# A change to a kernel

A Trainium2 kernel in Tile. Each change is traced through the code before it is run; then its result is given, and at the end why.

## The inputs

From the reference program:

~~~python
D_MODEL = 1024
BATCH = 1
SEQ = 512
DEPTH = 2
N_EVEN = (DEPTH + 1) // 2
N_ODD = DEPTH // 2
GLA_HEADS = 4
GLA_DK = 64
GLA_DV = 128
GLA_GATE_RANK = 16
GLA_GATE_TAU = 16.0
GLA_CHUNK = 64
DSA_HEADS = 4
DSA_HEAD_DIM = 128
IDX_HEADS = 8
IDX_DIM = 64
DSA_TOPK = 256
POOL_WINDOWS = (2, 4, 8, 16)
POOL_GROUPS = 4
POOL_CH = 128
SB_HEADS = 4
SB_HEAD_DIM = 128
BLOCK_Q = 128
ROPE_THETA = 10000.0
NORM_EPS = 1e-6
D_FF = ((8 * D_MODEL + 3 * 256 - 1) // (3 * 256)) * 256
AB_SPLITS = (GLA_HEADS * GLA_DK, GLA_HEADS * GLA_DK, GLA_HEADS * GLA_DV, GLA_GATE_RANK,
             GLA_HEADS * GLA_DV,
             DSA_HEADS * DSA_HEAD_DIM, DSA_HEADS * DSA_HEAD_DIM, DSA_HEADS * DSA_HEAD_DIM,
             IDX_HEADS * IDX_DIM, IDX_DIM, IDX_HEADS)
AB_IN = sum(AB_SPLITS)
D_MIX_AB = GLA_HEADS * GLA_DV + DSA_HEADS * DSA_HEAD_DIM
CD_SPLITS = (POOL_GROUPS * POOL_CH, SB_HEADS * SB_HEAD_DIM, SB_HEADS * SB_HEAD_DIM,
             SB_HEADS * SB_HEAD_DIM)
~~~

The reference program's inputs, by name, type and shape:

~~~text
x: float32 [1, 512, 1024]
c: float32 [1, 1024]
positions: int32 [1, 512]
ada_w: float32 [2, 1024, 6144]
ada_b: float32 [2, 6144]
mix_norm: float32 [2, 1024]
ffn_norm: float32 [2, 1024]
ffn_w1: float32 [2, 1024, 5632]
ffn_w2: float32 [2, 2816, 1024]
ab_w_in: float32 [1, 1024, 3672]
gla_gate_up: float32 [1, 16, 256]
gla_gate_b: float32 [1, 256]
gla_out_norm: float32 [1, 128]
dsa_q_norm: float32 [1, 128]
dsa_k_norm: float32 [1, 128]
ab_w_out: float32 [1, 1024, 1024]
cd_w_in: float32 [1, 1024, 2048]
pool_w: float32 [1, 4, 128, 128]
pool_scale: float32 [1, 512]
sb_q_norm: float32 [1, 128]
sb_k_norm: float32 [1, 128]
cd_w_out: float32 [1, 1024, 1024]
~~~

## The kernel

This version passes the check below. Parts that the changes do not touch are left out, as marked.

~~~python
import math
import numpy as np
import concourse.bass as bass
import concourse.tile as tile
from concourse import mybir
from concourse._compat import with_exitstack
F32 = mybir.dt.float32
F32R = mybir.dt.float32r
BF16 = mybir.dt.bfloat16
I32 = mybir.dt.int32
AF = mybir.ActivationFunctionType
ALU = mybir.AluOpType
PSUM = bass.MemoryType.PSUM
P = 128
T = 512
D = 1024
KD = D // P
NTB = T // P
FF = 2816
NF = FF // P
# ... lines 21 to 28 left out
def _consts():
    parts = []
    def add(name, a):
        a = np.broadcast_to(np.asarray(a, np.float32), (P, np.asarray(a).shape[-1]))
        KC[name] = (sum(q.shape[1] for q in parts), a.shape[1])
        parts.append(a)
# ... lines 35 to 40 left out
    col = q[i % 32] * np.where(i % 64 < 32, -1.0, 1.0)
    add("fcol", col[:, None])
# ... lines 43 to 53 left out
_KC = _consts()
_KA = ("ident", "ones", "addmask", "topmask", "gmask", "strict", "tri")
@with_exitstack
def trunk(ctx, tc, x, c, positions, ada_w, ada_b, ffn_w1, ffn_w2, ab_w_in, gla_gate_up,
          dsa_q_norm, dsa_k_norm, ab_w_out, cd_w_in, pool_w, cd_w_out, prm, w0, kc, out):
    nc = tc.nc
    act = nc.scalar.activation
    V = nc.vector
    G = nc.gpsimd
# ... lines 63 to 69 stand in the diff
    heap = ctx.enter_context(tc.tile_pool(name="heap", bufs=HEAP))
    tiny = ctx.enter_context(tc.tile_pool(name="tiny", bufs=8))
    pp = ctx.enter_context(tc.tile_pool(name="pp", bufs=8, space=PSUM))
    ET = mybir.EngineType
    MANUAL = {ET.PE, ET.Activation, ET.DVE, ET.Pool}
    ctx.enter_context(tc.manual_schedule(engines={ET.PE}))
    uid = [0]
    def nm(s):
        uid[0] += 1
        return f"{s}_{uid[0]}"
    def slot(dt=F32, w=512, name="s"):
        return heap.tile([P, w], dt, tag="s", name=nm(name))
    def bank(name="b"):
# ... lines 83 to 88 stand in the diff
        return (wp.tile([P, w], F32R, tag="whi", name=nm("whi")),
                wp.tile([P, w], F32R, tag="wlo", name=nm("wlo")))
    lo_eng = [nc.vector]
    def split(hi, lo, src):
        act(hi, src, AF.Copy)
        lo_eng[0].tensor_tensor(lo, src, hi, op=ALU.subtract)
    def mm3(ps, ah, al, bh, bl, first, last):
        mm(ps, ah, bh, start=first, stop=False)
        mm(ps, ah, bl, start=False, stop=False)
        mm(ps, al, bh, start=False, stop=last)
    def mm3_late(ps, ops):
        n = len(ops)
        for i, (ah, al, bh, bl, w_is_a) in enumerate(ops):
            mm(ps, ah, bh, start=i == 0, stop=False)
            mm(ps, *((ah, bl) if w_is_a else (al, bh)), start=False, stop=False)
        for i, (ah, al, bh, bl, w_is_a) in enumerate(ops):
            mm(ps, *((al, bh) if w_is_a else (ah, bl)), start=False, stop=i == n - 1)
    cond = const.tile([P, 8], F32, name="cond")
    craw = const.tile([P, 8], F32, name="craw")
    nc.scalar.dma_start(craw, c[0].rearrange("(p j) -> p j", j=8))
    cond2 = const.tile([P, 16], F32, name="cond2")
    kt = const.tile([P, kc.shape[1]], F32, name="kt")
    K0 = 2 * P + 66
    nc.scalar.dma_start(kt[:, 0:K0], kc[:, 0:K0])
# ... lines 113 to 115 left out
    def K(name):
        o, w = KC[name]
        return kt[:, o:o + w]
# ... lines 119 to 121 left out
    G.memset(idle, 0.0)
    nhalf = const.tile([P, 8], F32, name="nhalf")
    G.memset(nhalf, -0.5)
    act(cond, craw, AF.Silu)
    condz = const.tile([P, 8, 32], F32, name="condz")
    G.memset(condz, 0.0)
    V.tensor_copy(condz[:, :, 0:1], cond.unsqueeze(2))
# ... lines 129 to 131 left out
    act(cond2, craw2, AF.Silu)
    xh = [[None, None] for _ in range(NTB)]
    def load_x(eng):
        for tb in range(NTB):
            for n in range(2):
                xh[tb][n] = slot(name="x")
                eng.dma_start(xh[tb][n], x[0, tb * P:(tb + 1) * P, n * 512:(n + 1) * 512])
# ... lines 139 to 149 left out
    def sincos(ang, sin_out, cos_out, shape3=None):
        w = ang.shape[-1]
        k = slot(w=w, name="rk")
        V.tensor_scalar(k, ang, 1.0 / (2 * math.pi), MAGIC, ALU.mult, ALU.add)
        yield
        V.tensor_scalar(k, k, -MAGIC, None, ALU.add)
        yield
        for cc in (C1, C2, C3):
            V.scalar_tensor_tensor(ang, k, -cc, ang, ALU.mult, ALU.add)
            yield
        V.tensor_scalar(ang, ang, LIM, -LIM, ALU.min, ALU.max)
        act(sin_out, ang, AF.Sin)
# ... lines 162 to 184 stand in the diff
            mm(ps[32 * g:32 * g + 32, :], condz[:, j, :], rows[j], start=j < 4, stop=j >= 4)
    def ada_strip(l, s, acc2, lag):
        src = ada_w[l].rearrange("(p j) n -> p j n", j=8)
# ... lines 188 to 200 stand in the diff
        ps = bank("ac")
        for k in range(8):
            mm(ps[:, k:k + 1], acc2[k // 4][:, (k % 4) * P:(k % 4 + 1) * P], ones[:, 0:1],
               start=True, stop=True)
        V.tensor_tensor(adaT[:, l, s * 8:s * 8 + 8], ps[:, 0:8],
                        prmT[:, l * 48 + s * 8:l * 48 + s * 8 + 8], op=ALU.add)
    def ada_amul(l, which):
# ... lines 208 to 254 stand in the diff
            mm(ps[:, 2 * k:2 * k + 2], acc2[k // 4][:, (k % 4) * P:(k % 4 + 1) * P], K("sel"),
               start=True, stop=True)
        at = slice(s0 * 8, s0 * 8 + 16)
        V.tensor_tensor(adaT[:, l, at].rearrange("p (v k) -> p k v", v=2),
                        ps[:, 0:16].rearrange("p (k v) -> p k v", v=2),
# ... lines 260 to 289 stand in the diff
            ps = bank("gb")
            for i in range(2):
                mm(ps, onesr, acc2[n][i], start=i == 0, stop=i == 1)
            act(g[:, n * 512:(n + 1) * 512], ps, AF.Copy)
        return g
    def rstd(dst, src, n, inv):
        G.tensor_scalar(dst, src, inv, EPS, ALU.mult, ALU.add)
        G.tensor_tensor(dst, dst, nhalf[:, 0:n], op=ALU.pow)
    def norm_tb(tb):
        ss = small(2, "ss")
        for n in range(2):
            junk = slot(BF16, name="junk")
            act(junk, xh[tb][n], AF.Square, accum_out=ss[:, n:n + 1])
        r = small(1, "r")
        G.tensor_tensor(r, ss[:, 0:1], ss[:, 1:2], op=ALU.add)
        rstd(r, r, 1, 1.0 / D)
        xn = [slot(name="xn"), slot(name="xn")]
        for n in range(2):
            V.tensor_scalar(xn[n], xh[tb][n], r, None, ALU.mult)
        return xn
    class H:
        pass
    def new_h():
# ... lines 313 to 325 stand in the diff
        lo = h.lo[k // 2][:, k % 2, t0:t0 + w]
        if hi_act:
            act(hi, h32, AF.Copy)
        else:
            V.tensor_copy(hi, h32)
        V.tensor_tensor(lo, h32, hi, op=ALU.subtract)
    def hT(h, k, a, b):
        return h.hi[k // 2][:, k % 2, a:b], h.lo[k // 2][:, k % 2, a:b]
    def load_cols(w, c0, n):
        rt = raw_tile()
        r3 = rt[:, 0:8 * n].rearrange("p (k n) -> p k n", k=8)
        nc.sync.dma_start(r3, w.rearrange("(k p) n -> p k n", p=P)[:, :, c0:c0 + n])
        return r3
    def cols_tile(r3, j):
        hi, lo = whl()
        h3 = hi.rearrange("p (k n) -> p k n", k=8)
        l3 = lo.rearrange("p (k n) -> p k n", k=8)
        split(h3, l3, r3[:, :, j * P:(j + 1) * P])
        return h3, l3
    def load_rows(w, k0, nk, c0, n):
        rt = raw_tile()
        r3 = rt[:, 0:nk * n].rearrange("p (k n) -> p k n", k=nk)
        nc.sync.dma_start(r3, w[k0 * P:(k0 + nk) * P, c0:c0 + n].rearrange("(k p) n -> p k n", p=P))
        return r3
    def f1(ps, w3, h, a, b, M=P, late=False):
        if late:
            mm3_late(ps, [(w3[0][:, k, 0:M], w3[1][:, k, 0:M]) + hT(h, k, a, b) + (True,) for k in range(KD)])
            return
        for k in range(KD):
            hh, hl = hT(h, k, a, b)
            mm3(ps, w3[0][:, k, 0:M], w3[1][:, k, 0:M], hh, hl, k == 0, k == KD - 1)
    def f1_pair(w, c0, h):
        r3 = load_cols(w, c0, 256)
        res = []
        for j in range(2):
            w3 = cols_tile(r3, j)
            ps = bank("f1")
            f1(ps, w3, h, 0, T, late=True)
            res.append(ps)
            yield ps
    def f2_weights(w, c0):
        ws = []
        for q in range(2):
            r3 = load_rows(w, 4 * q, 4, c0, 512)
            for j in range(2):
                hi, lo = whl()
                split(hi.rearrange("p (k n) -> p k n", k=2), lo.rearrange("p (k n) -> p k n", k=2),
                      r3[:, 2 * j:2 * j + 2, :])
                ws.append((hi, lo))
        return ws
    def f2_mm(ps, ws, h, tb, k0, k1):
        for k in range(k0, k1):
            hh, hl = hT(h, k, tb * P, (tb + 1) * P)
            hi, lo = ws[k // 2]
            s = slice((k % 2) * 512, (k % 2 + 1) * 512)
            mm3(ps, hh, hl, hi[:, s], lo[:, s], k == 0, k == KD - 1)
    def f2(w, c0, h, done):
        ws = f2_weights(w, c0)
        for half in range(2):
            tbs = (2 * half, 2 * half + 1)
            pss = [bank("f2") for _ in tbs]
# ... lines 387 to 406 left out
    def residual(tb, n, ps, g):
        tmp = slot(name="res")
        V.tensor_tensor(tmp, ps, g[:, n * 512:(n + 1) * 512], op=ALU.mult)
        V.tensor_tensor(xh[tb][n], xh[tb][n], tmp, op=ALU.add)
    def out_weights(w, half):
        ws = []
        for q in range(2):
            r3 = load_rows(w, 4 * half + 2 * q, 2, 0, D)
            for j in range(2):
                hi, lo = whl()
                split(hi, lo, r3[:, j, :])
                ws.append((hi, lo))
        return ws
    def out_mm(ws, mix, tb, n):
        ps = bank("op")
        for k in range(4):
            s = slice(n * 512, (n + 1) * 512)
            mh, ml = mix.at(k, tb)
            mm3(ps, mh, ml, ws[k][0][:, s], ws[k][1][:, s], k == 0, k == 3)
        return ps
    class Mix:
# ... lines 428 to 430 left out
        def put(self, i):
            if self.t[i] is None:
                self.t[i] = (slot(F32R, name="mixhi"), slot(F32R, name="mixlo"))
            return self.t[i]
        def at(self, k, tb):
            i, j = (tb, k) if self.by_tb else (k, tb)
            return tuple(q[:, j * P:(j + 1) * P] for q in self.t[i])
    def run(main, *sides, keep=()):
        live = [iter(g) for g in sides]
        for _ in main:
            live = [g for g in live if next(g, "end") != "end"]
            for g in keep:
                next(g, None)
        while live:
            live = [g for g in live if next(g, "end") != "end"]
    def delay(g, n):
        for _ in range(n):
            yield
        yield from g
    def times(g, n):
        g = iter(g)
        while True:
            for _ in range(n):
                if next(g, "end") == "end":
                    return
            yield
    def chain(*gens):
        for g in gens:
            yield from g
# ... lines 460 to 463 left out
    rows = {}
    ws0 = [None] * KD
    def st_ada(s_, n):
        src = ada_w[0].rearrange("(p j) n -> p j n", j=8)
        c0 = s_ * D + n * 512
        rows[s_, n] = []
        for q in range(2):
            if n == 0 or (s_, q) == (0, 1):
                for j in range(4 * q, 4 * q + 4):
                    r_ = slot(name="ar")
# ... lines 474 to 483 stand in the diff
        nc.sync.dma_start(wt[1], w0[k * P:(k + 1) * P, 512:624])
        ws0[k] = wt
    load_x(nc.sync)
    st_ada(1, 0)
    st_ada(0, 0)
    for k in range(4):
        st_w(k)
    st_ada(1, 1)
# ... lines 492 to 494 left out
    nc.sync.dma_start(kt[:, K0:], kc[:, K0:])
    wbank = bank("wm")
    def warm(n):
        for _ in range(n):
            mm(wbank, idle[:, 0:P], idle, start=True, stop=True)
    def st_row(s_, n):
        ps = bank("ad")
        ada_mm(ps, rows[s_, n], 0, 8)
        acc = slot(name="acc")
        act(acc, ps, AF.Copy)
        return acc
    def st_cols(n, accs):
        ps = bank("adac")
        for k in range(4):
            for s_ in range(2):
                mm(ps[:, s_ * 4 + k:s_ * 4 + k + 1], accs[s_][:, k * P:(k + 1) * P], ones[:, 0:1],
                   start=True, stop=True)
        ks = slice(4 * n, 4 * n + 4)
# ... lines 513 to 519 left out
    def st_tp(k):
        tp = bank("tp")
        for tb in range(NTB):
            st_tp1(tp, k, tb)
        return tp
    def st_h(k, tp):
        h32 = slot(name="h32")
        act(h32, tp, AF.Identity, scale=amul[:, 0, 0, k:k + 1], bias=adaT[:, 0, k:k + 1])
        hh, hl = hT(h0, k, 0, T)
        V.tensor_copy(hh, h32)
        V.tensor_tensor(hl, h32, hh, op=ALU.subtract)
    def st_w_split(k):
        wa, wb = ws0[k]
        whi, wlo = whl()
        act(whi[:, 0:512], wa, AF.Copy)
        act(whi[:, 512:624], wb, AF.Copy)
        V.tensor_tensor(wlo[:, 0:512], wa, whi[:, 0:512], op=ALU.subtract)
        V.tensor_tensor(wlo[:, 512:624], wb, whi[:, 512:624], op=ALU.subtract)
        return whi, wlo
    acc_ps = []
    def st_mm(k, w):
        whi, wlo = w
        if not acc_ps:
            acc_ps.extend(bank("ko") for _ in range(5))
        hh, hl = hT(h0, k, 0, T)
        tiles = [(acc_ps[i][0:112 if i == 4 else P], slice(i * P, 624 if i == 4 else (i + 1) * P))
                 for i in (4, 0, 1, 2, 3)]
        for ps, c in tiles:
            mm(ps, whi[:, c], hh, start=k == 0, stop=False)
            mm(ps, wlo[:, c], hh, start=False, stop=False)
        for ps, c in tiles:
# ... lines 551 to 572 left out
    for tb in range(NTB):
        for k in range(4):
            st_tp1(tps[k], k, tb)
    for _ in rot_gen():
# ... lines 577 to 623 left out
        V.tensor_tensor(t, acc_ps[i], cosT, op=ALU.mult)
        V.tensor_tensor(t, t, sq, op=ALU.add)
        iqr.append(t)
    iqs = []
    def iq_split(i):
        t = iqr[i]
        for e in range(2):
            a, b = slice(64 * e, 64 * e + 64), slice(64 - 64 * e, 128 - 64 * e)
            s2 = slot(F32R, name="iqs")
# ... lines 633 to 647 left out
        for tb in range(NTB):
# ... lines 649 to 704 left out
    def topk():
        for tb in (1, 2, 3):
            n = P * (tb + 1)
            acc = slot(w=n, name="isc")
# ... lines 709 to 723 left out
    def select():
        rounds = [(tb, r) for r in range(16) for tb in (3, 2, 1)]
        for i, (tb, r) in enumerate(rounds):
            acc = iscore[tb - 1]
# ... lines 728 to 738 left out
        for ps in f1_pair(w_ab, 256, h0):
# ... lines 740 to 745 left out
        for p, ps in enumerate(kps):
# ... lines 747 to 751 left out
        for p, ps in enumerate(f1_pair(w_ab, 0, h0)):
# ... lines 753 to 778 left out
    def head_rstd(raw, dst):
        ss = small(4, "hss")
# ... lines 781 to 834 left out
    def gla_state():
# ... lines 836 to 850 left out
        gst.append(slot(name="gst").rearrange("p (c q n) -> p c q n", c=2, q=2))
        for tb in range(NTB):
# ... lines 853 to 866 left out
            for cch in range(2):
# ... lines 868 to 870 left out
                for p in range(2):
                    dst = gst[n // 2][:, n % 2, p, :]
# ... lines 873 to 878 left out
    def gla_out():
# ... lines 880 to 889 left out
        def sB(tb):
            y = slot(name="gy")
            ss = small(4, "gss")
# ... lines 893 to 921 left out
        def sC(tb):
# ... lines 923 to 926 left out
            hi, lo = mixA.put(tb)
# ... lines 928 to 939 left out
    def dsa():
        units = [(tb, hh) for tb in range(NTB) for hh in range(4)]
        stt = {}
        def s1(u):
# ... lines 944 to 960 left out
        def s2(u):
# ... lines 962 to 970 left out
        def s3(u):
# ... lines 972 to 977 left out
            hi, lo = (q[:, hh * P:(hh + 1) * P] for q in mixB.put(tb))
# ... lines 979 to 991 left out
    ada0 = {}
    sst = small_stuff()
    for s_ in (2, 3, 4):
        ada0[s_] = []
    ad = delay(chain(*(ada_strip(0, s_, ada0[s_], 1) for s_ in (2, 3, 4))), 2)
# ... lines 997 to 1006 left out
        delay(gla_state(), 7), delay(gla_out(), 8), keep=(ad,))
    lo_eng[0] = nc.vector
    g = gatep.tile([P, D], F32, tag="g", name=nm("gate"))
    for n in range(2):
        ps = bank("gb")
        mm(ps, ones, ada0[2][n], start=True, stop=True)
        V.tensor_tensor(g[:, n * 512:(n + 1) * 512], ps, gb0[n], op=ALU.add)
    def outproj_first(w, half, mix, g):
        ws = out_weights(w, half)
        for tb in range(NTB):
            for n in range(2):
                ps = out_mm(ws, mix, tb, n)
                residual(tb, n, ps, g)
# ... lines 1020 to 1022 left out
    for i, _ in enumerate(ds_):
        next(ad, None)
        if i % 2 == 1:
            next(op, None)
        if i in (8, 18):
            ada_fin(0, 3 + i // 18, ada0[3 + i // 18])
    for _ in ad:
        pass
    for _ in op:
        pass
    def boundary(ws, mix, g, l, which, nxt):
        h = new_h()
        xa = []
        for tb in range(3):
            for n in range(2):
                residual(tb, n, out_mm(ws, mix, tb, n), g)
            if tb < 2:
                xa.append(norm_tb(tb))
        for n in range(2):
            for k in range(4 * n, 4 * n + 4):
                h_k(h, l, which, xa, k, 0, False)
            residual(3, n, out_mm(ws, mix, 3, n), g)
        return tail(h, l, which, nxt)
    def tail(h, l, which, nxt):
        xb = [norm_tb(2), norm_tb(3)]
        it = nxt(h)
        next(it)
        next(it)
        next(it)
        for k in range(8):
            h_k(h, l, which, xb, k, 256, False)
        for _ in it:
            pass
        return h
    def ffn_first(l):
        w1 = ffn_w1[l]
        def nxt(h):
            rg = load_cols(w1, 0, 256)
            ru = load_cols(w1, FF, 256)
            pss = []
            for i in range(2):
                for r3 in (rg, ru):
                    w3 = cols_tile(r3, i)
                    ps = bank("f1")
                    f1(ps[:, 0:256], w3, h, 0, 256, late=True)
                    pss.append((ps, w3))
                    yield
            for ps, w3 in pss:
                f1(ps[:, 256:512], w3, h, 256, 512)
# ... lines 1072 to 1140 stand in the diff
        hn = None if last else new_h()
        xa = []
        for tb in range(NTB):
            for n in range(2):
                if tb == 3 and not last:
                    for k in range(4 * n, 4 * n + 4):
                        h_k(hn, l + 1, 0, xa, k, 0, False)
                for i, q in last4:
                    mmk(i, q, tb, n)
                residual(tb, n, acc[tb][n], g)
                if last:
                    nc.sync.dma_start(out[0, tb * P:(tb + 1) * P, n * 512:(n + 1) * 512], xh[tb][n])
            if tb < 2 and not last:
                xa.append(norm_tb(tb))
        if last:
# ... lines 1156 to 1166 stand in the diff
        ops = [[hT(h, k, tb * P, (tb + 1) * P)
                + tuple(q[:, (k % 2) * 512:(k % 2 + 1) * 512] for q in ws[k // 2]) + (False,)
                for k in range(KD)] for tb in range(2)]
        for kk in range(4):
            for tb in range(2):
                for k in (2 * kk, 2 * kk + 1):
                    hh, hl, whi, wlo, _ = ops[tb][k]
                    mm(pss[tb], hh, whi, start=k == 0, stop=False)
                    mm(pss[tb], hl, whi, start=False, stop=False)
            if kk % 2:
                yield
        for kk in range(4):
            for tb in range(2):
                for k in (2 * kk, 2 * kk + 1):
                    hh, hl, whi, wlo, _ = ops[tb][k]
                    mm(pss[tb], hh, wlo, start=False, stop=k == KD - 1)
            if kk % 2:
                yield
        for tb in range(2, 4):
# ... lines 1186 to 1192 stand in the diff
        tp = bank("tp")
        for hh in range(4):
            nc.tensor.transpose(tp[:, hh * P:(hh + 1) * P], a[:, hh * P:(hh + 1) * P], ident)
        if outs[0] == "tb":
            dst = [(outs[1][tb][0], outs[1][tb][1], tp)]
        else:
            dst = [tuple(t[:, tb * P:(tb + 1) * P] for t in outs[1][hh]) + (tp[:, hh * P:(hh + 1) * P],)
                   for hh in range(4)]
        for hi, lo, src in dst:
            act(hi, src, AF.Copy, scale=sc)
        for hi, lo, src in dst:
            V.scalar_tensor_tensor(lo, src, sc, hi, ALU.mult, ALU.subtract)
    def sb_norm(outs, scale_col, extra, pend):
        sc = const.tile([P, 1], F32, name=nm("sbsc"))
        V.tensor_scalar(sc, prm2T[:, scale_col:scale_col + 1], extra, None, ALU.mult)
        def done(tb, ps):
            rw = slot(name="sraw")
            act(rw, ps, AF.Copy)
# ... lines 1211 to 1213 left out
            V.tensor_tensor(rw3, rw3, r.unsqueeze(2).to_broadcast([P, 4, P]), op=ALU.mult)
            pend.add(lambda: transpose_split(rw, outs, tb, sc))
        return done
    def in_cd():
        sb["q"] = [(slot(F32R, name="sqhi"), slot(F32R, name="sqlo")) for _ in range(4)]
        sb["k"] = [(slot(F32R, name="skhi"), slot(F32R, name="sklo")) for _ in range(4)]
        pend = Pend(3)
        qd = sb_norm(("head", sb["q"]), 7, 1.0, pend)
        for tb in range(NTB):
            qd(tb, h2.first[tb])
        yield from pend.over(f2(w_cd, 1024, h2, sb_norm(("tb", sb["k"]), 8, P ** -0.5, pend)))
        yield from pend.over(pool_mix(pend))
        sb["v"] = [slot(name="sv") for _ in range(NTB)]
        yield from pend.over(f2(w_cd, 1536, h2, lambda tb, ps: act(sb["v"][tb], ps, AF.Copy)))
# ... lines 1228 to 1230 left out
    tc.keep_in_program_order(V.tensor_copy(tri, K("tri")))
    UN = (((0, 0),), ((1, 0), (3, 384)), ((2, 0),))
    UW = (512, 512, 256)
    where = {0: (0, 0), 1: (1, 0), 3: (1, 384), 2: (2, 0)}
    def diag(ap, u):
        if u == 1:
            return ap.rearrange("p (a b) -> p a b", b=P)[:, 0::3, :]
        return ap[:, 0:P].unsqueeze(1)
# ... lines 1239 to 1241 left out
    def sbatt():
        zz = {}
        def stA(hh):
# ... lines 1245 to 1247 left out
            for u, js in enumerate(UN):
                z = bank("z")
                for j, o in js:
# ... lines 1251 to 1253 left out
                    mm3(z[:, o:o + n], kh, kl, qh, ql, True, True)
                zb.append(z)
# ... lines 1256 to 1270 left out
            lo = [slot(F32R, w=w, name="splo") for w in UW]
# ... lines 1272 to 1276 left out
        def stB(hh):
            zs, hi, lo = zz[hh]
            pss = []
            for u, js in enumerate(UN):
                ps = bank("sn")
                for j, o in js[::-1]:
                    n = T - P * j
                    ops = []
                    for j2 in range(j, 4):
                        u2, o2 = where[j2]
                        d = (j2 - j) * P
                        for t in (hi, lo):
                            ops.append((tri if j2 == j else onesr, t[u2][:, o2:o2 + T - P * j2], o + d))
                    for i, (lt, r, c0) in enumerate(ops):
                        mm(ps[:, c0:o + n], lt, r, start=i == 0, stop=i == len(ops) - 1)
                pss.append(ps)
            for u, w in enumerate(UW):
                V.tensor_tensor(zs[u], zs[u], pss[u][:, 0:w], op=ALU.subtract)
            for u in range(3):
                d = diag(zs[u], u)
                G.affine_select(d, d, [[0, 2 if u == 1 else 1], [1, P]], ALU.is_gt, NEG, base=0,
# ... lines 1298 to 1300 left out
        def stC(hh):
            zs, _, _ = zz.pop(hh)
            o = bank("so")
            for j in range(4):
                u, c0 = where[j]
                mm(o[:, j * P:T], sb["v"][j][:, hh * P:(hh + 1) * P], zs[u][:, c0:c0 + T - j * P],
                   start=j == 0, stop=j == 3)
            hi, lo = mixD.put(hh)
            act(hi, o, AF.Copy)
            V.tensor_tensor(lo, o, hi, op=ALU.subtract)
# ... lines 1311 to 1314 left out
    def pool_mix(pend):
# ... lines 1316 to 1318 left out
        for c0 in (0, 256):
            for ps in f1_pair(w_cd, c0, h2):
                u = slot(name="pu")
                act(u, ps, AF.Copy)
                s = u
                sft = 1
                for _ in range(gi + 1):
                    s2 = slot(name="ps")
                    V.tensor_tensor(s2[:, sft:T], s[:, sft:T], s[:, 0:T - sft], op=ALU.add)
                    V.tensor_copy(s2[:, 0:sft], s[:, 0:sft])
                    s = s2
# ... lines 1330 to 1332 left out
                V.scalar_tensor_tensor(po, s, 1.0 / w, u, ALU.mult, ALU.subtract)
                t16 = small(16, "t16")
                V.tensor_tensor(t16, s[:, 0:16], K("icnt")[:, gi * 16:gi * 16 + 16], op=ALU.mult)
                V.tensor_tensor(po[:, 0:16], t16, u[:, 0:16], op=ALU.subtract)
                pend.add(lambda gi=gi, po=po: pool_out(gi, po, pw))
                gi += 1
                yield
    def pool_out(gi, po, pw):
        ps = bank("py")
        mm(ps, pw[:, gi * P:(gi + 1) * P], po, start=True, stop=True)
        sc = prm2T[:, 3 + gi:4 + gi]
        hi, lo = mixC.put(gi)
        act(hi, ps, AF.Copy, scale=sc)
        V.scalar_tensor_tensor(lo, ps, sc, hi, ALU.mult, ALU.subtract)
# ... lines 1347 to 1364 stand in the diff
def _arrays(inputs):
    a = {n: np.ascontiguousarray(inputs[n]) for n in _INS}
    a["prm"] = np.ascontiguousarray(np.concatenate([inputs[n].reshape(-1, P) for n in _PRM]).T)
    w = inputs["ab_w_in"][0]
    a["w0"] = np.ascontiguousarray(np.concatenate([w[:, 3088:3672], w[:, 1000:1040]], axis=1))
    a["kc"] = _KC
    return a
def kernel(**inputs):
    import concourse.bacc as _bacc
# ... lines 1374 to 1376 left out
    for name, a in _arrays(inputs).items():
        arrays[f"in_{name}_dram"] = a
        aps.append(nc.dram_tensor(f"in_{name}_dram", a.shape, mybir.dt.from_np(a.dtype),
                                  kind="ExternalInput").ap())
    out = nc.dram_tensor("out_0_dram", (1, T, D), F32, kind="ExternalOutput").ap()
# ... lines 1382 to 1385 left out
~~~

## The check

Each version is built for the chip and then run in the instruction-level simulator with its race detector on. The run must end, and the outputs must be finite and agree with the reference within bounds. A version can fail by a data race, a semaphore race, a deadlock, NaN or inf, wrong values, a read of memory that it has not written, or a refusal by the build. The simulator fills memory that was never written with NaN and refuses most reads of bytes that still belong to an earlier tile. Tile gives a tile its slot at its first write; tiles of one tag take their slots in the order in which the code first writes them, while other ready work may be reordered; a deadlock over slots is found when the kernel is built.

## Change 1, to the kernel above

~~~diff
--- before.py
+++ after.py
@@ -63,7 +63,7 @@
     mm = nc.tensor.matmul
     const = ctx.enter_context(tc.tile_pool(name="const", bufs=1))
     rawp = ctx.enter_context(tc.tile_pool(name="rawp", bufs=2))
-    adap = ctx.enter_context(tc.tile_pool(name="adap", bufs=1))
+    adap = ctx.enter_context(tc.tile_pool(name="adap", bufs=2))
     wp = ctx.enter_context(tc.tile_pool(name="wp", bufs=4))
     hp = ctx.enter_context(tc.tile_pool(name="hp", bufs=4))
     gatep = ctx.enter_context(tc.tile_pool(name="gatep", bufs=1))
@@ -83,6 +83,8 @@
         return pp.tile([P, 512], F32, tag="b", name=nm(name))
     def small(w=1, name="t"):
         return tiny.tile([P, w], F32, tag=f"t{w}", name=nm(name))
+    def ada_tile():
+        return adap.tile([P, 1024], F32, tag="ada", name=nm("ada"))
     def raw_tile():
         return rawp.tile([P, 2048], F32, tag="raw", name=nm("raw"))
     def whl(w=1024):
@@ -162,23 +164,6 @@
         act(k, ang, AF.Abs)
         act(cos_out, k, AF.Sin, bias=K("halfpi"), scale=-1.0)
         yield
-    def ada_acc(dst, rt, q, E):
-        if E is G:
-            r3 = rt.rearrange("p (j n) -> p j n", j=4)
-            E.tensor_tensor(r3, r3, cond[:, 4 * q:4 * q + 4].unsqueeze(2).to_broadcast([P, 4, 512]), op=ALU.mult)
-            E.tensor_tensor(rt[:, 0:1024], rt[:, 0:1024], rt[:, 1024:2048], op=ALU.add)
-            if q:
-                E.tensor_tensor(dst, dst, rt[:, 0:512], op=ALU.add)
-                E.tensor_tensor(dst, dst, rt[:, 512:1024], op=ALU.add)
-            else:
-                E.tensor_tensor(dst, rt[:, 0:512], rt[:, 512:1024], op=ALU.add)
-            return
-        for j in range(4):
-            r, c_ = rt[:, j * 512:(j + 1) * 512], cond[:, 4 * q + j:4 * q + j + 1]
-            if q + j == 0:
-                E.tensor_scalar(dst, r, c_, None, ALU.mult)
-            else:
-                E.scalar_tensor_tensor(dst, r, c_, dst, ALU.mult, ALU.add)
     def ada_mm(ps, rows, j0, j1):
         for j in range(j0, j1):
             g = j % 4
@@ -188,13 +173,16 @@
         for n in range(2):
             acc = slot(name="acc")
             for q in range(2):
-                rt = adap.tile([P, 2048], F32, tag="ada", name=nm("ada")).rearrange("p (j n) -> p j n", j=8)
                 c0 = s * D + n * 512 + q * 256
-                tc.keep_in_program_order(nc.sync.dma_start(rt, src[:, :, c0:c0 + 256]))
+                rows = []
+                for h in range(2):
+                    rt = ada_tile().rearrange("p (j n) -> p j n", j=4)
+                    tc.keep_in_program_order(nc.sync.dma_start(rt, src[:, 4 * h:4 * h + 4, c0:c0 + 256]))
+                    rows += [rt[:, j] for j in range(4)]
                 for _ in range(lag):
                     yield
                 ps = bank("ad")
-                ada_mm(ps[:, 0:256], [rt[:, j] for j in range(8)], 0, 8)
+                ada_mm(ps[:, 0:256], rows, 0, 8)
                 act(acc[:, q * 256:(q + 1) * 256], ps[:, 0:256], AF.Copy)
             acc2.append(acc)
     def ada_cols(l, s, acc2):
@@ -208,47 +196,48 @@
         V.scalar_tensor_tensor(amul[:, l, which, :], adaT[:, l, 8 + 24 * which:16 + 24 * which], 1.0,
                                prmT[:, 96 + 16 * which + l * 8:104 + 16 * which + l * 8],
                                ALU.add, ALU.mult)
-    def ada_vec(l, s, acc2, E, lag):
+    def ada_acc(dst, rt, col, first):
+        r3 = rt.rearrange("p (j n) -> p j n", j=2)
+        for j in range(2):
+            if first and j == 0:
+                V.tensor_scalar(dst, r3[:, j], col(j), None, ALU.mult)
+            else:
+                V.scalar_tensor_tensor(dst, r3[:, j], col(j), dst, ALU.mult, ALU.add)
+    def ada_vec(l, s, acc2):
+        src = ada_w[l].rearrange("(p j) n -> p j n", j=8)
         for n in range(2):
-            acc2.append(slot(name="acc"))
-            if s in (2, 5):
-                b = slot(w=512, name="abrow")
-                nc.scalar.dma_start(b[0:1], ada_b[l:l + 1, s * D + n * 512:s * D + (n + 1) * 512])
-            for q in range(2):
-                c0 = s * D + n * 512
-                rt = adap.tile([P, 2048], F32, tag="ada", name=nm("ada"))
-                ld = nc.sync.dma_start(
-                    rt.rearrange("p (j n) -> p j n", j=4),
-                    ada_w[l].rearrange("(p j) n -> p j n", j=8)[:, 4 * q:4 * q + 4, c0:c0 + 512])
-                tc.keep_in_program_order(ld)
-                for _ in range(lag):
-                    yield
-                ada_acc(acc2[n], rt, q, E)
-            if s in (2, 5):
-                E.tensor_tensor(acc2[n][0:1], acc2[n][0:1], b[0:1], op=ALU.add)
-                hi, lo = slot(F32R, name="acchi"), slot(F32R, name="acclo")
-                E.tensor_copy(hi, acc2[n])
-                E.tensor_tensor(lo, acc2[n], hi, op=ALU.subtract)
-                acc2[n] = hi, lo
-    def ada_pair(l, s0, acc2):
+            c0 = s * D + n * 512
+            acc = slot(name="acc")
+            b = slot(w=512, name="abrow")
+            nc.scalar.dma_start(b[0:1], ada_b[l:l + 1, c0:c0 + 512])
+            for q in range(4):
+                rt = ada_tile()
+                tc.keep_in_program_order(nc.sync.dma_start(
+                    rt.rearrange("p (j n) -> p j n", j=2), src[:, 2 * q:2 * q + 2, c0:c0 + 512]))
+                yield
+                ada_acc(acc, rt, lambda j: cond[:, 2 * q + j:2 * q + j + 1], q == 0)
+            V.tensor_tensor(acc[0:1], acc[0:1], b[0:1], op=ALU.add)
+            hi, lo = slot(F32R, name="acchi"), slot(F32R, name="acclo")
+            V.tensor_copy(hi, acc)
+            V.tensor_tensor(lo, acc, hi, op=ALU.subtract)
+            acc2.append((hi, lo))
+    def ada_pair(l, s0):
         src = ada_w[l].rearrange("(p j) n -> p j n", j=16)
+        acc2 = []
         for n in range(2):
             dst = slot(name="acc")
             acc2.append(dst)
-            for q in range(4):
-                rt = adap.tile([P, 2048], F32, tag="ada", name=nm("ada"))
-                r3 = rt.rearrange("p (j n) -> p j n", j=4)
+            for q in range(8):
+                rt = ada_tile()
+                r3 = rt.rearrange("p (j n) -> p j n", j=2)
                 for v in range(2):
                     c0 = (s0 + v) * D + n * 512
-                    ld = nc.sync.dma_start(r3[64 * v:64 * v + 64], src[:, 4 * q:4 * q + 4, c0:c0 + 512])
-                    tc.keep_in_program_order(ld)
+                    tc.keep_in_program_order(nc.sync.dma_start(
+                        r3[64 * v:64 * v + 64], src[:, 2 * q:2 * q + 2, c0:c0 + 512]))
                 yield
-                for j in range(4):
-                    c_ = cond2[:, 4 * q + j:4 * q + j + 1]
-                    if q + j == 0:
-                        V.tensor_scalar(dst, r3[:, j], c_, None, ALU.mult)
-                    else:
-                        V.scalar_tensor_tensor(dst, r3[:, j], c_, dst, ALU.mult, ALU.add)
+                ada_acc(dst, rt, lambda j: cond2[:, 2 * q + j:2 * q + j + 1], q == 0)
+        yield
+        pair_fin(l, s0, acc2)
     def pair_fin(l, s0, acc2):
         ps = bank("ac")
         for k in range(8):
@@ -260,30 +249,10 @@
                         prmT[:, l * 48 + s0 * 8:l * 48 + s0 * 8 + 16].rearrange("p (v k) -> p k v", v=2),
                         op=ALU.add)
         ada_amul(l, s0 // 3)
-    def after(g, n, fn):
-        for i, _ in enumerate(g):
-            if i == n:
-                fn()
-            yield
     def ada_fin(l, s, acc2):
         ada_cols(l, s, acc2)
         if s in (1, 4):
             ada_amul(l, s // 3)
-    def ada_seq(l, ss, store, fin, E=None, lag=1):
-        prev = []
-        for s in ss:
-            store[s] = []
-            for i, _ in enumerate(ada_vec(l, s, store[s], E or V, lag)):
-                if i == 2:
-                    for q in prev:
-                        ada_fin(l, q, store[q])
-                    prev = []
-                yield
-            if fin and s not in (2, 5):
-                prev = [s]
-        if prev:
-            yield
-            ada_fin(l, prev[0], store[prev[0]])
     def gate_bcast(acc2):
         g = gatep.tile([P, D], F32, tag="g", name=nm("gate"))
         for n in range(2):
@@ -313,13 +282,19 @@
         h = H()
         h.hi = [hp.tile([P, 2, T], F32R, tag="hhi", name=nm("hhi")) for _ in range(4)]
         h.lo = [hp.tile([P, 2, T], F32R, tag="hlo", name=nm("hlo")) for _ in range(4)]
+        h.f = {}
         return h
     def h_k(h, l, which, xns, k, t0, hi_act):
         w = P * len(xns)
         tp = bank("tp")
         for i, xn in enumerate(xns):
             nc.tensor.transpose(tp[:, i * P:(i + 1) * P], xn[k // 4][:, (k % 4) * P:(k % 4 + 1) * P], ident)
-        h32 = slot(w=w, name="h32")
+        if which:
+            if k % 2 == 0:
+                h.f[k // 2, t0 // 256] = slot(name="hf").rearrange("p (k t) -> p k t", k=2)
+            h32 = h.f[k // 2, t0 // 256][:, k % 2]
+        else:
+            h32 = slot(w=w, name="h32")
         act(h32, tp[:, 0:w], AF.Identity, scale=amul[:, l, which, k:k + 1],
             bias=adaT[:, l, which * 24 + k:which * 24 + k + 1])
         hi = h.hi[k // 2][:, k % 2, t0:t0 + w]
@@ -474,10 +449,11 @@
                     nc.sync.dma_start(r_, src[:, j, c0:c0 + 512])
                     rows[s_, n].append(r_)
             else:
-                t = raw_tile() if s_ else adap.tile([P, 2048], F32, tag="ada", name=nm("ada"))
-                t = t.rearrange("p (j n) -> p j n", j=4)
-                nc.sync.dma_start(t, src[:, 4 * q:4 * q + 4, c0:c0 + 512])
-                rows[s_, n] += [t[:, j] for j in range(4)]
+                w = 4 if s_ else 2
+                for j in range(4 * q, 4 * q + 4, w):
+                    t = (raw_tile() if s_ else ada_tile()).rearrange("p (j n) -> p j n", j=w)
+                    nc.sync.dma_start(t, src[:, j:j + w, c0:c0 + 512])
+                    rows[s_, n] += [t[:, i] for i in range(w)]
     def st_w(k):
         wt = slot(name="w0a"), slot(w=112, name="w0b")
         nc.sync.dma_start(wt[0], w0[k * P:(k + 1) * P, 0:512])
@@ -1072,69 +1048,221 @@
             h.first = [p_ for p_, _ in pss]
             yield
         return nxt
-    def ffn(l, h, g, side=(), side2=(), last=False, nxt=None):
+    NP = 4
+    NQ = (NF - NP) // 2
+    def ffn(l, h, g, side2=(), last=False, nxt=None):
         w1, w2 = ffn_w1[l], ffn_w2[l]
-        side = iter(side)
-        gt = []
-        for i in range(NF):
-            gt.append(slot(name="g"))
+        gt = {}
         def glu(i, pg, pu):
             s = slot(name="silu")
             act(s, pg, AF.Silu)
+            gt[i] = slot(name="g")
             V.tensor_tensor(gt[i], s, pu, op=ALU.mult)
         for i in range(2):
             glu(i, h.first[2 * i], h.first[2 * i + 1])
         acc = [[None, None] for _ in range(NTB)]
+        gs = [None] * NF
+        def gsplit(src):
+            ghi, glo = slot(F32R, name="ghi"), slot(F32R, name="glo")
+            split(ghi, glo, src)
+            return ghi, glo
+        def kt_load(i):
+            kt.r3 = load_rows(w2, i, 2, 0, D)
         def kt(i):
-            if i % 2 == 0:
-                kt.r3 = load_rows(w2, i, 2, 0, D)
+            if i % 2 == 0 and i:
+                kt_load(i)
             hi, lo = whl()
             split(hi, lo, kt.r3[:, i % 2, :])
-            ghi, glo = slot(F32R, name="ghi"), slot(F32R, name="glo")
-            split(ghi, glo, gt[i])
-            return ghi, glo, hi, lo
+            if i < NP:
+                t = gsplit(gt[i])
+                gs[i] = [t + (0,), t + (256,)]
+            elif i % 2 == 0:
+                t = [gsplit(gt[i, n]) for n in range(2)]
+                for p in range(2):
+                    gs[i + p] = [t[n] + (256 * p,) for n in range(2)]
+            return hi, lo
         def mmk(i, q, tb, n):
             if acc[tb][n] is None:
                 acc[tb][n] = bank("w2")
-            ghi, glo, hi, lo = q
+            ghi, glo, o = gs[i][tb // 2]
+            hi, lo = q
+            t = slice(o + (tb % 2) * P, o + (tb % 2 + 1) * P)
             s = slice(n * 512, (n + 1) * 512)
-            mm3(acc[tb][n], ghi[:, tb * P:(tb + 1) * P], glo[:, tb * P:(tb + 1) * P], hi[:, s], lo[:, s],
-                i == 0, i == NF - 1)
+            mm3(acc[tb][n], ghi[:, t], glo[:, t], hi[:, s], lo[:, s], i == 0, i == NF - 1)
         def w1_tile(i):
             if i % 2 == 0:
                 w1_tile.r = [load_cols(w1, i * P, 256), load_cols(w1, FF + i * P, 256)]
             return [cols_tile(r3, i % 2) for r3 in w1_tile.r]
+        ht = {}
+        f = h.f
+        def t_split(name, src, j, dst=None):
+            hi, lo = dst or (slot(F32R, name="thi"), slot(F32R, name="tlo"))
+            h3, l3 = (q if dst else q.rearrange("p (k t) -> p k t", k=2) for q in (hi, lo))
+            split(h3, l3, src)
+            ht[name, j] = h3, l3
+        def t_sums():
+            for j in range(2):
+                V.tensor_tensor(f[j, 0], f[j, 1], f[j, 0], op=ALU.subtract)
+                V.tensor_tensor(f[j, 1], f[j + 2, 1], f[j, 1], op=ALU.subtract)
+                V.tensor_tensor(f[j + 2, 1], f[j + 2, 1], f[j, 0], op=ALU.subtract)
+                V.tensor_tensor(f[j + 2, 0], f[j + 2, 0], f[j + 2, 1], op=ALU.subtract)
+                t_split("T2", f[j + 2, 1], j)
+                yield
+            for name, (r, c_) in (("T3", (0, 1)), ("T1", (0, 0))):
+                for j in range(2):
+                    t_split(name, f[j + r, c_], j)
+                yield
+        def t4_split():
+            for j in range(2):
+                t_split("T4", f[j + 2, 0], j, (h.hi[j][:, :, 256:512], h.lo[j][:, :, 256:512]))
+        def moving(name, k):
+            if name == "B11":
+                return hT(h, k, 0, 256)
+            if name == "B21":
+                return hT(h, k + 4, 0, 256)
+            if name == "B22":
+                return hT(h, k + 4, 256, 512)
+            return tuple(q[:, k % 2] for q in ht[name, k // 2])
+        raw = {}
+        def q_load(n):
+            c0 = (FF if n % 2 else 0) + (NP + n // 2 * 2) * P
+            if n % 3 == 2:
+                ts = [ada_tile().rearrange("p (k n) -> p k n", k=4) for _ in range(2)]
+                for r, t in enumerate(ts):
+                    nc.sync.dma_start(t, w1[512 * r:512 * r + 512, c0:c0 + 256].rearrange("(k p) n -> p k n", p=P))
+            else:
+                r3 = load_cols(w1, c0, 256)
+                ts = [r3[:, 0:4], r3[:, 4:8]]
+            raw[n] = ts
+        wq = {}
+        NS = 7 * NQ
+        def prep(s):
+            if s == NS:
+                kts.append(kt(0))
+            if s == NS + 1:
+                kts.append(kt(1))
+            if s >= NS:
+                return
+            q, st = divmod(s, 7)
+            (a11, a12), (a21, a22) = raw[2 * q], raw[2 * q + 1]
+            if st == 0:
+                prep.x = gatep.tile([P, D], F32, tag="g", name=nm("s1")).rearrange("p (k n) -> p k n", k=4)
+                V.tensor_tensor(prep.x, a21, a22, op=ALU.add)
+            if st == 1:
+                prep.y = [slot(name="s2").rearrange("p (k n) -> p k n", k=4) for _ in range(2)]
+                for p in range(2):
+                    c_ = slice(p * P, (p + 1) * P)
+                    V.tensor_tensor(prep.y[p], prep.x[:, :, c_], a11[:, :, c_], op=ALU.subtract)
+            if st == 2:
+                V.tensor_tensor(a21, a11, a21, op=ALU.subtract)
+            if st == 3:
+                for p in range(2):
+                    V.tensor_tensor(prep.y[p], a12[:, :, p * P:(p + 1) * P], prep.y[p], op=ALU.subtract)
+            hi, lo = (t.rearrange("p (k n) -> p k n", k=4) for t in whl())
+            if st in (2, 6):
+                for p in range(2):
+                    c_ = slice(p * P, (p + 1) * P)
+                    split(hi[:, :, c_], lo[:, :, c_], prep.y[p])
+            else:
+                split(hi, lo, {0: a11, 1: a12, 3: a21, 4: prep.x, 5: a22}[st])
+            wq[s] = hi, lo
+            if st == 3 and 2 * q + 3 < 2 * NQ:
+                q_load(2 * q + 3)
+            if st == 5 and 2 * q + 4 < 2 * NQ:
+                q_load(2 * q + 4)
+            if s == NS - 7:
+                kt_load(0)
+        STEPS = (("a", True, "B11"), ("b", True, "B21"), ("a", False, "T2"), ("c", True, "T3"),
+                 ("a", False, "T1"), ("c", False, "T4"), ("a", False, "B22"))
+        cur = {}
+        ends = {}
+        def step_mm(s):
+            bk, start, mv = STEPS[s % 7]
+            if start:
+                cur[bk] = bank("f1")
+            hi, lo = wq.pop(s)
+            for p in range(2):
+                ps = cur[bk][:, p * 256:(p + 1) * 256]
+                for k in range(4):
+                    c_ = slice(p * P, (p + 1) * P)
+                    bh, bl = moving(mv, k)
+                    mm(ps, hi[:, k, c_], bh, start=start and k == 0, stop=False)
+                    mm(ps, hi[:, k, c_], bl, start=False, stop=False)
+                    mm(ps, lo[:, k, c_], bh, start=False, stop=k == 3)
+        def keep(name, src, fn=AF.Copy):
+            ends[name] = slot(name="e")
+            act(ends[name], src, fn)
+        def fin_t2(i):
+            V.tensor_tensor(ends["s"], ends["s"], ends["f"], op=ALU.mult)
+            gt[i, 1] = ends["s"]
+        def post(s):
+            q, st = divmod(s, 7)
+            i = NP + 2 * q
+            a, b, c_ = cur["a"], cur.get("b"), cur.get("c")
+            if st == 0:
+                keep("p1", a)
+                if q:
+                    fin_t2(i - 2)
+            elif st == 1:
+                V.tensor_tensor(ends["p1"], b, ends["p1"], op=ALU.add)
+            elif st == 2:
+                keep("u2", a)
+                act(ends["p1"], ends["p1"], AF.Silu)
+            elif st == 3:
+                keep("p7", c_)
+            elif st == 4:
+                keep("u4", a)
+            elif st == 5:
+                V.tensor_tensor(ends["u2"], c_, ends["u2"], op=ALU.add)
+                V.tensor_tensor(ends["p7"], ends["u4"], ends["p7"], op=ALU.add)
+                ends["f"] = ends["p7"]
+            else:
+                V.tensor_tensor(ends["p1"], ends["p1"], ends["u2"], op=ALU.mult)
+                gt[i, 0] = ends["p1"]
+                keep("s", a, AF.Silu)
+                if s == NS - 1:
+                    fin_t2(i)
+        kts = []
         with tc.manual_schedule(engines=MANUAL):
             nxt_t = w1_tile(2)
-            kts = []
-            for i in range(2, NF):
-                cur = nxt_t
-                if i + 1 < NF:
+            sums = t_sums()
+            for i in range(2, NP):
+                cur_t = nxt_t
+                if i + 1 < NP:
                     nxt_t = w1_tile(i + 1)
+                    for n in range(3):
+                        q_load(n)
                 else:
-                    kts += [kt(0), kt(1)]
+                    prep(0)
+                    prep(1)
                 pss = []
-                for w3 in cur:
+                for n, w3 in enumerate(cur_t):
                     ps = bank("f1")
                     f1(ps, w3, h, 0, T)
                     pss.append(ps)
+                    if i == NP - 1 and n == 0:
+                        prep(2)
+                    next(sums, None)
                 glu(i, *pss)
-                next(side, None)
-            for _ in side:
-                pass
-            g = g() if callable(g) else g
+            for s in range(NS):
+                prep(s + 3)
+                step_mm(s)
+                post(s)
+                if s == 1:
+                    t4_split()
             NT_ = 4
             side2 = iter(side2)
             for i in range(NF - NT_):
-                if i % 2 == 0:
-                    next(side2, None)
                 if i + 2 < NF:
                     kts.append(kt(i + 2))
                 for tb in range(NTB):
+                    if tb % 2 == 0:
+                        next(side2, None)
                     for n in range(2):
                         mmk(i, kts[i], tb, n)
             for _ in side2:
                 pass
+        g = g()
         for i in range(NF - NT_ + 2, NF):
             kts.append(kt(i))
         last4 = [(i, kts[i]) for i in range(NF - NT_, NF)]
@@ -1156,11 +1284,9 @@
             return None
         return tail(hn, l + 1, 0, nxt)
     h1 = boundary(out_weights(ab_w_out[0], 1), mixB, g, 0, 1, ffn_first(0))
-    ada1 = {}
-    adap0, adap1 = [], []
-    side0 = chain(ada_seq(0, (5,), ada0, True), ada_pair(1, 0, adap0),
-                  after(ada_seq(1, (2,), ada1, False), 2, lambda: pair_fin(1, 0, adap0)))
-    side0b = ada_pair(1, 3, adap1)
+    ada1 = {s_: [] for s_ in range(2, 6)}
+    ada0[5] = []
+    side0 = chain(ada_vec(0, 5, ada0[5]), ada_pair(1, 0), ada_vec(1, 2, ada1[2]))
     def cd_first(h):
         ws = f2_weights(cd_w_in[0], 512)
         pss = [bank("f2") for _ in range(NTB)]
@@ -1186,7 +1312,7 @@
             f2_mm(pss[tb], ws, h, tb, 0, 8)
         h.first = pss
         yield
-    h2 = ffn(0, h1, lambda: gate_bcast(ada0[5]), side0, side0b, nxt=cd_first)
+    h2 = ffn(0, h1, lambda: gate_bcast(ada0[5]), side0, nxt=cd_first)
     w_cd = cd_w_in[0]
     sb = {}
     def transpose_split(a, outs, tb, sc):
@@ -1347,18 +1473,21 @@
     tc.keep_in_program_order(nc.scalar.preload_act_table_set(EXPLN))
     gl = {}
     def fin1():
-        pair_fin(1, 3, adap1)
-        yield
         gl["g1"] = gate_bcast(ada1[2])
         yield
     def l1_main():
         yield from in_cd()
         yield from outproj_first(cd_w_out[0], 0, mixC, gl["g1"])
     lo_eng[0] = nc.gpsimd
-    run(l1_main(), fin1(), delay(sbatt(), 6))
+    ad = chain(*(ada_strip(1, s_, ada1[s_], 1) for s_ in (3, 4)))
+    run(l1_main(), fin1(), delay(sbatt(), 6), keep=(ad,))
+    for _ in ad:
+        pass
+    for s_ in (3, 4):
+        ada_fin(1, s_, ada1[s_])
     lo_eng[0] = nc.vector
     h3 = boundary(out_weights(cd_w_out[0], 1), mixD, gl["g1"], 1, 1, ffn_first(1))
-    ffn(1, h3, lambda: gate_bcast(ada1[5]), ada_seq(1, (5,), ada1, False), last=True)
+    ffn(1, h3, lambda: gate_bcast(ada1[5]), ada_vec(1, 5, ada1[5]), last=True)
 _INS = ["x", "c", "positions", "ada_w", "ada_b", "ffn_w1", "ffn_w2", "ab_w_in", "gla_gate_up",
         "dsa_q_norm", "dsa_k_norm", "ab_w_out", "cd_w_in", "pool_w", "cd_w_out"]
 _PRM = ["ada_b", "mix_norm", "ffn_norm", "gla_gate_b", "gla_out_norm", "pool_scale", "sb_q_norm", "sb_k_norm"]
~~~

### Trace

1. The hunks, in order.
 - `adap` goes from `bufs=1` to `bufs=2`, and `ada_tile()` gives [128,1024] F32 under tag "ada", so the bytes stay the same (8 KiB per partition).
 - The old `ada_acc` goes. `ada_strip` loads two half tiles per q, and `ada_mm` sums them into a "b" bank.
 - `ada_vec` and `ada_pair` are rewritten on half tiles. `ada_pair` now ends with `pair_fin`. `after` and `ada_seq` go.
 - `new_h` and `h_k` keep fp32 h in `h.f` (heap, tag "s").
 - `st_ada` loads half tiles.
 - `ffn` gets a seven-product block scheme for NF tiles 4 to 21 (banks `cur["a"]`, `"b"`, `"c"`; pools whl, raw, ada, g, heap). `side` goes, `side2` is stepped twice per i, and `g = g()` moves after the w2 loop.
 - `side0` is now passed as `side2`, layer 1 uses `ada_strip` for s 3 and 4, and `fin1` loses `pair_fin`.

2. `ada_strip` and `st_ada`. The rows are `rt[:, j]` of two tiles of [128,4,256], eight rows in all. With `lag` 1 both tiles are live at once, and `bufs=2` holds exactly two. The next q is loaded after `ada_mm` of this one. In `st_ada`, s=0 uses two "ada" tiles of two rows each for one q, if only (0,1) with n=1 or similar reaches that branch; part of the condition's surroundings is left out. This closes for the printed lines.

3. `h.f`. For `which`=1, k even makes a slot viewed [128,2,256], and `h32` is `[:, k % 2]`, width 256. `boundary` passes two xa tiles and `tail` two xb tiles, so w=256 fits, and t0//256 is 0 or 1. All eight pieces are written before `t_sums`. This closes.

4. Algebra of the scheme. NP=4, NQ=9, NS=63. `raw[2q]` is the gate (a11, a12) and `raw[2q+1]` the up part (a21, a22). `t_sums` gives f[j,0]=B12−B11=T1, f[j,1]=B22−B12=T3, f[j+2,1]=B22−T1=T2, f[j+2,0]=B21−T2=T4. The weights are S1=a21+a22, S2=S1−a11, S3=a11−a21, S4=a12−S2. C11=P1+P2; C12=P1+P6+P5+P3; C21=P1+P6+P7+P4; C22=P1+P6+P5+P7. `post` forms these sums, provided each bank accumulates from step to step. The algebra is sound.

5. Do the banks accumulate? `step_mm` writes `cur[bk][:, p * 256:(p + 1) * 256]` with `start=start and k == 0` for p=0 and then p=1, in one bank. The Trainium skill's PSUM page says that a first matmul clears the written bits of the whole 2 KiB bank on the quadrants it writes. So p=1's start at step 0 clears the bits of columns 0:256, which hold P1. At step 2 "a" has start False, and the p=0 matmul finds clear bits and overwrites P1 with P6. Bank "c" does the same at steps 3 and 5: P7 is replaced. Half of the tiles would get wrong sums. This is a fault in values if the kernel reaches a run.

6. Slots of the prepared weights. `whl` has four slots. `prep(s + 3)` precedes `step_mm(s)`, so s to s+3 are live: four. At i=3, `cur_t` holds two, `prep(0)` and `prep(1)` take the other two, and `prep(2)` comes after the first f1. Raw tiles: n=0 and 1 raw, 2 ada (two halves), 3 and 4 raw, 5 ada. Load 2q+3 at st 3 takes the slot of 2q, whose last read (a12) is in st 3. Load 2q+4 at st 5 takes the slot of 2q+1, last read (a22) there. At s=56 `kt_load(0)` follows n=16 in raw and takes n=15's slot, done in q=7. This closes. The heap's size, HEAP, is in lines left out, so its pressure is not formed.

7. `t4_split` at s=1 overwrites tokens 256:512 of k 0..3. Their last readers are the f1 calls for i=3, earlier on PE; B11 reads 0:256, and B22 reads k+4. T4 is read at st 5. This closes.

8. PSUM banks in the w2 loop. `pp` has `bufs=8`, and every bank is tag "b". At i=0 the loop calls `mmk(0, kts[0], tb, n)` for four tb and two n, and each finds `acc[tb][n] is None` and takes `bank("w2")`. That is eight tiles, all eight slots. Each accumulates until `i == NF - 1`, in the `last4` loop, and is read by `residual(tb, n, acc[tb][n], g)`. So none is released before `last4`.

9. Does anything in that window ask for a ninth bank? `side2` is now `chain(ada_vec(0, 5, ...), ada_pair(1, 0), ada_vec(1, 2, ...))` in layer 0. `ada_vec` takes no bank and yields 2 × 4 = 8 times. `ada_pair` yields 2 × 8 = 16 times, then once more, and on the next resume runs `pair_fin`, whose first line is `ps = bank("ac")`. Counting the calls: 8 + 17 yields, so call 26 runs it. The loop makes two calls per i (`tb % 2 == 0`), and i runs 0 to 17, 36 calls. Call 26 falls at i=12, tb=2, with all eight "w2" banks open.

10. Can that bank find a slot? Its first write is `mm(ps[:, 2 * k:2 * k + 2], ...)` on PE. PE is in manual order, by the outer `manual_schedule(engines={ET.PE})` and by MANUAL here. The matmul must therefore stand in the PE queue ahead of the later `mmk` calls for i=12 to 21. It waits for the release of one w2 tile; that release needs `residual`, which needs the i=21 matmuls, which stand behind it on PE. That is a cycle. In the version before, `side2` was `ada_pair` without `pair_fin`, which ran in `fin1`; the first-phase side work, where banks were free, held the other one. The suspicion is not closed by any line: it is a deadlock over slots.

11. The moved `g = g()`. It stands after the loop and before `last4`. `gate_bcast` does `ps = bank("gb")` and writes it with `mm(ps, onesr, ...)`. The eight w2 tiles are still open, and each `residual` reads `g`. This second ninth-bank request closes the same cycle, in layer 0 and again in layer 1, even if step 10's were absent. Before, the call stood ahead of the w2 loop.

12. Layer 1. `ada_strip` for s 3 and 4 runs as `keep`, each taking a bank briefly, followed by `ada_fin` before `boundary`, so `adaT` for which=1 is written before its first read. `ada_vec(1, 5)` yields 8 times and needs no bank. No new finding here beyond step 11.

13. Weighing. Step 5's lost partial sums would give wrong values at run time, but the build comes first. Steps 8 to 11 show nine live tiles on eight slots with PE in fixed order, on every schedule, since tiles of one tag take slots in code order and PE may not be reordered. The build is expected to find this deadlock, first at `pair_fin`'s `bank("ac")` in layer 0, with `gate_bcast` as a second instance.

Verdict before the run: it deadlocks (chance of passing: 3 in 100).

### Result

The version deadlocked.

~~~text
DeadlockException: Deadlock detected!
Tile ac_1279_6517 (needed by I-6518, InstMatmult from kernel.py::244) is waiting for a slot of tag 'b' of pool 'pp' (bufs=8); all of that tag's slots are held by w2_1184_5972, w2_1185_5976, w2_1186_5980, w2_1187_5984, w2_1189_5992, w2_1190_5996, w2_1191_6000, w2_1192_6004.
Tile whi_1288_6583 (needed by I-6585, InstActivation from kernel.py::95) is waiting for a slot of tag 'whi' of pool 'wp' (bufs=4); all of that tag's slots are held by whi_1260_6405, whi_1268_6451, whi_1273_6491, whi_1283_6545.
Tile raw_1304_6671 (needed by I-6672, InstDMACopy from kernel.py::323) is waiting for a slot of tag 'raw' of pool 'rawp' (bufs=2); all of that tag's slots are held by raw_1272_6489, raw_1287_6581.
Tile ada_1286_6567 (needed by I-6568, InstDMACopy from kernel.py::215) is waiting for a slot of tag 'ada' of pool 'adap' (bufs=2); all of that tag's slots are held by ada_1282_6531, ada_1285_6551.
If the tiles on a line above must be live at the same time, raise bufs= for their tag or give some of them another tag.
  line 1511, in kernel: with tile.TileContext(nc) as tc:
~~~

## Trying a fix

Steps 8 to 11 already found this fault: eight w2 tiles hold tag 'b' of pool 'pp' (bufs=8) while PE waits with ac_1279_6517, the bank of `pair_fin`. The whi, raw and ada lines follow from it. `gate_bcast` repeats it, and step 5's second start is mended too.

~~~diff
--- before.py
+++ after.py
@@ -222,7 +222,6 @@
             V.tensor_tensor(lo, acc, hi, op=ALU.subtract)
             acc2.append((hi, lo))
-    def ada_pair(l, s0):
+    def ada_pair(l, s0, acc2):
         src = ada_w[l].rearrange("(p j) n -> p j n", j=16)
-        acc2 = []
         for n in range(2):
             dst = slot(name="acc")
@@ -237,6 +236,4 @@
                 yield
                 ada_acc(dst, rt, lambda j: cond2[:, 2 * q + j:2 * q + j + 1], q == 0)
-        yield
-        pair_fin(l, s0, acc2)
     def pair_fin(l, s0, acc2):
         ps = bank("ac")
@@ -1187,5 +1184,5 @@
                     c_ = slice(p * P, (p + 1) * P)
                     bh, bl = moving(mv, k)
-                    mm(ps, hi[:, k, c_], bh, start=start and k == 0, stop=False)
+                    mm(ps, hi[:, k, c_], bh, start=start and p == 0 and k == 0, stop=False)
                     mm(ps, hi[:, k, c_], bl, start=False, stop=False)
                     mm(ps, lo[:, k, c_], bh, start=False, stop=k == 3)
@@ -1263,5 +1260,4 @@
             for _ in side2:
                 pass
-        g = g()
         for i in range(NF - NT_ + 2, NF):
             kts.append(kt(i))
@@ -1276,5 +1272,10 @@
                 for i, q in last4:
                     mmk(i, q, tb, n)
-                residual(tb, n, acc[tb][n], g)
+                ps = acc[tb][n]
+                if tb == 0 and n == 0:
+                    ps = slot(name="w2s")
+                    act(ps, acc[tb][n], AF.Copy)
+                    g = g()
+                residual(tb, n, ps, g)
                 if last:
                     nc.sync.dma_start(out[0, tb * P:(tb + 1) * P, n * 512:(n + 1) * 512], xh[tb][n])
@@ -1287,5 +1288,10 @@
     ada1 = {s_: [] for s_ in range(2, 6)}
     ada0[5] = []
-    side0 = chain(ada_vec(0, 5, ada0[5]), ada_pair(1, 0), ada_vec(1, 2, ada1[2]))
+    pair0 = []
+    side0 = chain(ada_vec(0, 5, ada0[5]), ada_pair(1, 0, pair0), ada_vec(1, 2, ada1[2]))
+    def fin0():
+        g = gate_bcast(ada0[5])
+        pair_fin(1, 0, pair0)
+        return g
     def cd_first(h):
         ws = f2_weights(cd_w_in[0], 512)
@@ -1313,5 +1319,5 @@
         h.first = pss
         yield
-    h2 = ffn(0, h1, lambda: gate_bcast(ada0[5]), side0, nxt=cd_first)
+    h2 = ffn(0, h1, fin0, side0, nxt=cd_first)
     w_cd = cd_w_in[0]
     sb = {}
~~~

The first finished w2 bank is copied to a heap slot before the gate is built. Its release serves the two gate banks and then `pair_fin` in turn, and `amul` is still ready before tb 3. In `step_mm` one start per bank clears both halves, so the second half overwrites and later steps add. One more heap slot is needed, whose total is left out. Bank or heap pressure of the new layer 1 strips, which the first deadlock hid, is the larger risk. Chance of passing: 66 in 100.

The patched version stopped with an error in the simulator.

~~~text
RuntimeError: I-3885: start=False matmul into f1_934_3872 outside an open accumulation group in that PSUM bank (none started, already stopped, or the data belongs to another group): missing start=True?
~~~

### A second try, on top of the first

The build now completes, so the slot deadlock is gone; the first patch's treatment of step 5 fell short. I-3885 stands 13 numbers after tile f1_934_3872. The first half in `step_mm` issues 4 × 3 = 12 matmuls, its last with `stop=k == 3`, so the 13th is likely the second half's first matmul: start False, in a group already stopped. The unpatched two starts clear the first half's bits, and steps 2, 4, 5 and 6 also resume stopped groups. A repair can keep the partial sums without resuming them. Holding groups open would need `post` to read open banks; instead each product gets a fresh bank, each half a complete group, and `post` adds P1+P6, +P5, +P3 and P7+P4 in SBUF.

~~~diff
--- before.py
+++ after.py
@@ -1170,19 +1170,17 @@
             if s == NS - 7:
                 kt_load(0)
-        STEPS = (("a", True, "B11"), ("b", True, "B21"), ("a", False, "T2"), ("c", True, "T3"),
-                 ("a", False, "T1"), ("c", False, "T4"), ("a", False, "B22"))
+        STEPS = ("B11", "B21", "T2", "T3", "T1", "T4", "B22")
         cur = {}
         ends = {}
         def step_mm(s):
-            bk, start, mv = STEPS[s % 7]
-            if start:
-                cur[bk] = bank("f1")
+            mv = STEPS[s % 7]
+            cur["p"] = bank("f1")
             hi, lo = wq.pop(s)
             for p in range(2):
-                ps = cur[bk][:, p * 256:(p + 1) * 256]
+                ps = cur["p"][:, p * 256:(p + 1) * 256]
                 for k in range(4):
                     c_ = slice(p * P, (p + 1) * P)
                     bh, bl = moving(mv, k)
-                    mm(ps, hi[:, k, c_], bh, start=start and p == 0 and k == 0, stop=False)
+                    mm(ps, hi[:, k, c_], bh, start=k == 0, stop=False)
                     mm(ps, hi[:, k, c_], bl, start=False, stop=False)
                     mm(ps, lo[:, k, c_], bh, start=False, stop=k == 3)
@@ -1196,20 +1194,23 @@
             q, st = divmod(s, 7)
             i = NP + 2 * q
-            a, b, c_ = cur["a"], cur.get("b"), cur.get("c")
+            a = cur["p"]
             if st == 0:
                 keep("p1", a)
                 if q:
                     fin_t2(i - 2)
+                keep("u2", a)
             elif st == 1:
-                V.tensor_tensor(ends["p1"], b, ends["p1"], op=ALU.add)
+                V.tensor_tensor(ends["p1"], a, ends["p1"], op=ALU.add)
             elif st == 2:
-                keep("u2", a)
+                V.tensor_tensor(ends["u2"], a, ends["u2"], op=ALU.add)
                 act(ends["p1"], ends["p1"], AF.Silu)
             elif st == 3:
-                keep("p7", c_)
+                keep("p7", a)
             elif st == 4:
-                keep("u4", a)
+                ends["u4"] = slot(name="e")
+                V.tensor_tensor(ends["u4"], a, ends["u2"], op=ALU.add)
             elif st == 5:
-                V.tensor_tensor(ends["u2"], c_, ends["u2"], op=ALU.add)
+                V.tensor_tensor(ends["u2"], ends["u2"], ends["p7"], op=ALU.add)
+                V.tensor_tensor(ends["u2"], a, ends["u2"], op=ALU.add)
                 V.tensor_tensor(ends["p7"], ends["u4"], ends["p7"], op=ALU.add)
                 ends["f"] = ends["p7"]
@@ -1217,5 +1218,7 @@
                 V.tensor_tensor(ends["p1"], ends["p1"], ends["u2"], op=ALU.mult)
                 gt[i, 0] = ends["p1"]
-                keep("s", a, AF.Silu)
+                V.tensor_tensor(ends["u4"], a, ends["u4"], op=ALU.add)
+                act(ends["u4"], ends["u4"], AF.Silu)
+                ends["s"] = ends["u4"]
                 if s == NS - 1:
                     fin_t2(i)
~~~

Every product now starts and stops each half in its own bank, and only data is read afterwards, so no stopped group is resumed. The sums are U2=P1+P6, U4=U2+P5, C21=U2+P7+P4, C22=U4+P7 and C12=U4+P3. The copy u2 lives two steps longer, but the four temporaries of step 4 do not grow. The build passed before with similar slot use. The remaining risk is a value or race fault later in the run, not yet reached at I-3885. Chance of passing: 79 in 100.

The patched version passed the check.

The run confirms that the build ends, the race detector finds nothing and the outputs agree; the patched version was not run on a chip. The patch cures the slot deadlock. It gives up the accumulation of the products across steps in PSUM, for more VectorE adds in SBUF. The first forecast's "the second half overwrites and later steps add" was not tested: the simulator refused I-3885 before any value was compared. No hunk was run alone.

## Why change 1 failed

The rule comes from the code and the message: a bank asked for while all eight slots of tag 'b' hold open accumulators must not stand ahead, in the fixed PE order, of the matmuls that free one. Before the change, `pair_fin` ran in `side0`, ahead of the w2 loop, or in `fin1`, and `g()` stood ahead of that loop.

A second rule concerns `step_mm`. By the Trainium skill's PSUM page a start clears the written bits of the whole bank on its quadrants, so two halves that are resumed later cannot each start there. The first try's run adds that, as the message puts it, the simulator refused I-3885, here a start=False matmul outside an open accumulation group. This second point is the simulator's: by the same page the stop flag changes nothing on the chip, where the first try's single start per bank would let the second half overwrite and the later steps add. Against the first try, the new banks of the second therefore only meet the simulator's rule, while the fault of the two starts is removed in both. A complete group per half, with the sums formed in SBUF, meets both.

On a chip. The build stops while the instructions are being ordered, so no program exists and nothing reaches a chip.

The trace in hindsight. Steps 8 to 10 decided it, and their count (call 26, i=12, `tb`=2) holds. Step 2 is false in "if only (0,1) with n=1 or similar reaches that branch": `if n == 0 or (s_, q) == (0, 1)` sends (0,1) to row slots, and for s=0 only q=0 with n=1 reaches the half tiles. Step 6 left the heap unsummed because HEAP is not printed. Step 11's second ninth bank stands by the code, not run. Step 5's lost sums rest on the PSUM page, and no run showed them: the first try had already removed the second start, and was refused for a matmul outside an open group, which the trace did not foresee.

To carry over. When side work that takes a PSUM bank is moved into a loop holding accumulators, count live tiles of that tag against `bufs` at the exact generator step, with PE in manual order. Include what a generator runs after its last yield. Where two halves of one bank are accumulated over several steps, check each start against the whole bank, and for the simulator check, with matmuls called as in `step_mm` here, that none with start False follows the stop of its group on the same quadrants.
